# A change to a kernel

A Trainium2 kernel in raw Bass. Each change is traced through the code before it is run; then its result is given, and at the end why.

## The inputs

From the reference program:

~~~python
D_MODEL = 1024
BATCH = 1
SEQ = 512
DEPTH = 1
CHUNK = 64
EPS = 1e-6
FFN_DIM = 2816
GLA_HEADS = 4
GLA_DK = D_MODEL // 2
GLA_DV = D_MODEL
GLA_HK = GLA_DK // GLA_HEADS
GLA_HV = GLA_DV // GLA_HEADS
GLA_GK_RANK = 16
GLA_GATE_NORM = 16.0
SSM_D_INNER = 2 * D_MODEL
SSM_HEADDIM = 64
SSM_HEADS = SSM_D_INNER // SSM_HEADDIM
SSM_GROUPS = 8
SSM_HPG = SSM_HEADS // SSM_GROUPS
SSM_DSTATE = 128
SSM_CONV = 4
SSM_CONV_DIM = SSM_D_INNER + 2 * SSM_GROUPS * SSM_DSTATE
ATT_HEADS = 16
ATT_HD = D_MODEL // ATT_HEADS
ATT_W = ATT_HEADS * ATT_HD
ATT_LEFT_CHUNKS = 8
ATT_MAX_REL = 256
N_BRANCH = 3
IN_SIZES = (GLA_DK, GLA_DK, GLA_DV, GLA_DV, GLA_GK_RANK, SSM_D_INNER, SSM_CONV_DIM, SSM_HEADS, ATT_W, ATT_W, ATT_W, N_BRANCH * D_MODEL)
N_IN = sum(IN_SIZES)
kernel_name = 'hybrid_gla_ssd_chunkattn_macaron'
F32 = jnp.float32
~~~

The reference program's inputs, by name, type and shape:

~~~text
x: float32 [1, 512, 1024]
ffn1_norm: float32 [1, 1024]
ffn1_w_gate: float32 [1, 1024, 2816]
ffn1_w_up: float32 [1, 1024, 2816]
ffn1_w_down: float32 [1, 2816, 1024]
mix_norm: float32 [1, 1024]
w_in: float32 [1, 1024, 15408]
gla_w_gk: float32 [1, 16, 512]
gla_b_gk: float32 [1, 512]
gla_norm: float32 [1, 256]
ssm_conv_w: float32 [1, 4, 4096]
ssm_conv_b: float32 [1, 4096]
ssm_dt_bias: float32 [1, 32]
ssm_A_log: float32 [1, 32]
ssm_D: float32 [1, 32]
ssm_norm: float32 [1, 2048]
attn_rel_bias: float32 [1, 513, 16]
gate_bias: float32 [1, 3072]
w_branch_gla: float32 [1, 1024, 1024]
w_branch_ssm: float32 [1, 2048, 1024]
w_branch_attn: float32 [1, 1024, 1024]
w_out: float32 [1, 1024, 1024]
ffn2_norm: float32 [1, 1024]
ffn2_w_gate: float32 [1, 1024, 2816]
ffn2_w_up: float32 [1, 1024, 2816]
ffn2_w_down: float32 [1, 2816, 1024]
final_norm: float32 [1024]
~~~

## The kernel

This version passes the check below. Parts that the changes do not touch are left out, as marked.

~~~python
from contextlib import ExitStack
import numpy as np
import concourse.bass as bass
from concourse import mybir
F32 = mybir.dt.float32
F32R = mybir.dt.float32r
ALU = mybir.AluOpType
ACT = mybir.ActivationFunctionType
P = 128
T = 512
D = 1024
KT = D // P
FFN = 2816
FT = FFN // P
TT = T // P
CH = 64
NCH = T // CH
HG = 4
# ... lines 19 to 21 left out
NQ = 4
# ... lines 23 to 29 left out
LR_ROWS = 96
# ... lines 31 to 35 left out
N_GLA = N_MERGE1 + 3 * KT
N_ATT = N_GLA + 6 * HG
N_MERGE2 = N_ATT + 6 * NQ
# ... lines 39 to 45 left out
W_GLA = W_MERGE1 + 2 * KT
W_ATT = W_GLA + 6 * HG
W_MERGE2 = W_ATT + 6 * NQ
MERGE2_HEAD = ((0, 0), (0, 1), (0, 2), (1, 0), (1, 1), (1, 2), (0, 3), (1, 3))
# ... lines 50 to 53 left out
class At:
    def __init__(self, k, i=0, per=0):
        self.k, self.i, self.per = k, i, per
    def __add__(self, d):
        return At(self.k + d, self.i, self.per)
    @property
    def value(self):
        return self.k + self.per * self.i if self.per else self.k
    @property
    def slot(self):
        return self.k % RING
    @property
    def turn(self):
        return self.k // RING + ((self.per // RING) * self.i if self.per else 0)
    @property
    def free(self):
        return self.turn + 1
    @property
    def read(self):
        return self.turn + 2
ROUND = {
    "scalar": {
        "conv_begun": 4, "conv_tanh": 4, "x_copied": 1, "b_copied": 1, "decay_exp": 1, "z_tanh": 2,
        "ssm_squares": 4, "ssm_hi": 2,
        "gla_exp": 1, "gla_kt_copied": 1, "gla_r_tanh": 2, "gla_squares": 4, "gla_hi": 2,
        "att_p": 4, "att_pt_a": 4, "att_hi": 2,
    },
    "vector": {
        "conv_const": 1, "group_const": 1, "group_norm": 1, "da_masked": 1, "xdt_ready": 1, "xte_ready": 1, "cb_masked": 1,
# ... lines 83 to 96 stand in the diff
def after(name, r, j=0):
    return PER[name] * (r + 1) + j + 1
def last(name, r):
    return PER[name] * (r + 1) + PER[name] if not isinstance(r, int) or r >= 0 else PER[name]
def build(nc, a, out):
    ctx = ExitStack()
    with ctx:
        def sb(name, shape, dt=F32, stack=None):
            return (stack or ctx).enter_context(nc.sbuf_tensor(name, shape, dt))
# ... lines 106 to 113 left out
        ident = sb("ident", [P, P])
# ... lines 115 to 119 left out
        LR = sb("LR", [LR_ROWS, T], F32R)
        var4 = sb("var4", [P, TT])
        rstd4 = sb("rstd4", [P, TT])
        SC = sb("SC", [P, 24, HS])
        gconv = sb("gconv", [P, 20])
# ... lines 125 to 135 stand in the diff
        sq_pool = sb("sq_pool", [P, T], F32, r)
        sq = sb("sq", [P, 2, T], F32, r)
        diag = sb("diag", [P, TT, P], F32, r)
        HH = sb("HH", [P, FT, T], F32R, r)
        HL = sb("HL", [P, FT, T], F32R, r)
        hid = sb("hid", [P, RING, T], F32, r)
        r.close()
        r = ExitStack()
        SH = sb("SH", [P, 2 * NG, T], F32R, r)
        SL = sb("SL", [P, 2 * NG, T], F32R, r)
        w = ExitStack()
        XT = sb("XT", [P, 2, T], F32, w)
        BT = sb("BT", [P, T], F32, w)
        CT = sb("CT", [P, T], F32, w)
        CV = sb("CV", [P, 2, T], F32, w)
        TH = sb("TH", [P, 2, T], F32, w)
        ZS = sb("ZS", [P, TT, 256], F32, w)
        prep = ExitStack()
        dtv = sb("dtv", [P, T], F32, prep)
        dtw = sb("dtw", [P, 6, P], F32, prep)
        prep.close()
# ... lines 157 to 172 left out
        w = ExitStack()
# ... lines 174 to 183 left out
        w.close()
        AH = sb("AH", [P, KT, T], F32R, r)
        AL = sb("AL", [P, KT, T], F32R, r)
        merged = sb("merged", [P, KT, T], F32, r)
        w = ExitStack()
# ... lines 189 to 194 left out
        QH = sb("QH", [P, T], F32, w)
        KH = sb("KH", [P, T], F32, w)
        KT_ = sb("KT_", [P, T], F32, w)
        w.close()
        w = ExitStack()
# ... lines 200 to 216 stand in the diff
        ML = sb("ML", [P, KT, T], F32R, w)
        w.close()
        r.close()
        G = ctx.enter_context(nc.psum_tensor("G", [P, 3, T], F32))
        I01 = ctx.enter_context(nc.psum_tensor("I01", [P, 2 * T], F32))
        I2 = ctx.enter_context(nc.psum_tensor("I2", [P, T], F32))
        I34 = ctx.enter_context(nc.psum_tensor("I34", [P, 2 * T], F32))
        sems = {}
# ... lines 225 to 246 left out
        bias_landed = [sem(f"bias_landed{s}") for s in range(2)]
        bias_masked = sem("bias_masked")
# ... lines 249 to 252 left out
        def inc(ins, name):
            return ins.then_inc(sems[name], 1)
        HID0, GATE0, RES0 = 2, 1, 2
        def update(c):
            bank, k = c % 2, c // 2 % 2
            return (I01, I34)[c // 4][:, bank * T + k * 256:bank * T + (k + 1) * 256]
        def bc(ap, n):
# ... lines 260 to 265 stand in the diff
            slabs = a["slabs"]
            def load(n):
                sp.dma_start(RAW[:, n.slot:n.slot + 1, :],
                             slabs[bass.ds(n.value, 1)].rearrange("s p c -> p s c")
                             ).then_inc(slab_landed[n.slot], 16)
# ... lines 271 to 288 left out
        def _(pool):
# ... lines 290 to 325 left out
            def ffn(f):
                def tile(ft, t):
                    pool.wait_ge(gate_ready, FT * f + ft + 1)
                    nc.gpsimd.tensor_tensor(hid[:, t, :], hid[:, t, :], rms[:], ALU.mult).then_inc(gate_rms, 1)
# ... lines 330 to 360 left out
            for m in range(POOL_SQUARES):
# ... lines 362 to 364 left out
                dst = sq_pool if m else acc_pool
                nc.gpsimd.tensor_tensor(dst[:], h[:, m, :], h[:, m, :], ALU.mult).then_inc(pool_squared, 1)
                if m:
                    pool.wait_ge(pool_squared, 2 * m)
                    nc.gpsimd.tensor_tensor(acc_pool[:], acc_pool[:], sq_pool[:], ALU.add).then_inc(pool_squared, 1)
            norm(0)
            pool.wait_ge(wgk_landed, 3 * 16)
            nc.gpsimd.tensor_copy(WGK[:], wgk_raw).then_inc(wgk_split, 1)
            pool.wait_ge(wgk_split, 1)
            nc.gpsimd.tensor_tensor(WGK[32:64, :], wgk_raw[32:64, :], WGK[32:64, :].bitcast(F32),
                                    ALU.subtract).then_inc(wgk_split, 1)
# ... lines 376 to 378 left out
            for m in range(KT):
                pool.wait_ge(uh_ready, 16 + m + 1)
                nc.gpsimd.tensor_tensor(UL[:, m, :], ut[:, m % 3, :], UH[:, m, :].bitcast(F32),
                                        ALU.subtract).then_inc(ul_ready, 1)
# ... lines 383 to 393 left out
            for s in range(2):
                nc.gpsimd.memset(bias[0:CH, s, T - CH:T], MASKED).then_inc(bias_masked, 1)
# ... lines 396 to 400 left out
        def _(pe):
            for name, k in ROUND["tensor"].items():
                pe.sem_inc(sems[name], k)
            mm = nc.tensor.matmul
            def need_slab(n):
                pe.wait_ge(split_lo, n.value + 1)
            def blocks(dst, n, k0, k1, RH, RL, begin, end):
# ... lines 408 to 414 left out
            def fm(dst, n, RH, RL):
                need_slab(n)
                blocks(dst, n, 0, KT, RH, RL, True, True).then_inc(slab_done, 1)
# ... lines 418 to 444 left out
            def tm_tile(n, wn, j, thirds=range(3)):
# ... lines 446 to 448 left out
                dst = G[:, (wn + j // 2).slot, (j % 2) * 256:(j % 2 + 1) * 256]
# ... lines 450 to 503 left out
            def half(c):
                return slice(CH * (c % 2), CH * (c % 2) + CH)
# ... lines 506 to 511 left out
            def dt_sums():
# ... lines 513 to 516 left out
                for c in range(NCH):
                    dst = I2[:, 32 * (c // 2):32 * (c // 2) + 32] if c % 2 else \
# ... lines 519 to 569 left out
            def turn_back(src, dst, ready, g, done):
                pe.wait_ge(sems[ready], last(ready, g))
                for f in range(2):
                    for j in range(TT):
                        ins = nc.tensor.transpose(dst[:, f * T + j * P:f * T + (j + 1) * P],
                                                  src[:, j, f * P:(f + 1) * P], ident[:])
                inc(ins, done)
# ... lines 577 to 600 left out
            def output_part(n, wn, k0, k1, RH, RL, begin, end, block0=0):
                for which, (W, R) in enumerate(((WH, RH), (WH, RL), (WL, RH))):
                    for k in range(k0, k1):
                        b = block0 + k - k0
                        ins = mm(G[:, wn.slot, :], W[:, n.slot, b * P:(b + 1) * P], R[:, k, :],
                                 start=begin and which == 0 and k == k0, stop=end and which == 2 and k == k1 - 1)
                if end:
                    ins.then_inc(slab_done, 1)
# ... lines 609 to 650 left out
            for hd in range(HG):
                dst = (I01[:, 0:T], I01[:, T:], I34[:, 0:T], I34[:, T:])[hd]
# ... lines 653 to 662 left out
            def gla_a(hd):
# ... lines 664 to 670 left out
                for j in range(TT):
                    ins = nc.tensor.transpose(I34[:, j * P:(j + 1) * P], KT_[:, j * P:(j + 1) * P], ident[:])
                inc(ins, "gla_kt_turned")
            def gla_u(hd):
# ... lines 675 to 678 left out
                for c in range(4):
                    ins = mm(update(c), KK[half(c), c // 2, :], GV[half(c), c // 2, :],
                             start=True, stop=True)
                inc(ins, "gla_u_done")
                for c in range(4, 7):
                    ins = mm(update(c), KK[half(c), c // 2, :], GV[half(c), c // 2, :],
                             start=True, stop=True)
                inc(ins, "gla_u_done")
            def gla_o(hd):
# ... lines 688 to 690 left out
                for c in range(NCH):
                    j, s = c // 2, half(c)
                    dst = I01[s, j * 256:(j + 1) * 256]
                    mm(dst, GA[s, j, :], GV[s, j, :], start=True, stop=False)
                    ins = mm(dst, QT[:, c * CH:(c + 1) * CH], GS[:, c, :], start=False, stop=True)
                inc(ins, "gla_o_done")
            GLA_KINDS = ("fm", "tm", "fm", "tm")
            project(At(N_GLA), At(W_GLA), GLA_KINDS, {})
            pe.wait_ge(gk_dve, GK_EVICTED)
            for hd in range(HG - 1):
# ... lines 701 to 745 stand in the diff
                for k in range(begin, end):
                    if q == NQ:
                        merge2_piece(k)
                    elif k < 24:
                        n, wn = At(N_ATT + 6 * q + k // 6), At(W_ATT + 6 * q + k // 6)
                        if k % 6 == 0:
                            bank_free(wn)
                        fm_piece(G[:, wn.slot, :], n, UH, UL, k % 6)
                    else:
                        n, wn = At(N_ATT + 6 * q + 4), At(W_ATT + 6 * q + 4)
                        if k == 24:
                            bank_free(wn)
                            bank_free(wn + 1)
                        j, third = divmod(k - 24, 3)
                        tm_tile(n, wn, j, (third,))
            hd = HG - 1
            for begin, end, then in (
                    (0, 6, lambda: gla_a(hd)), (6, 10, lambda: gla_u(hd)), (10, 18, lambda: gla_o(hd)),
                    (18, 28, lambda: turn_back(GO, I34, "gla_o_ready", hd, "gla_turned"))):
                att_pieces(0, begin, end)
                then()
            att_pieces(0, 28, PIECES)
            BRANCH = ((UH, UL), (GH, GL), (UH, UL), (AH, AL))
            def merge2_part(kind, n, wn):
                output(n, wn, *BRANCH[kind])
            def merge2_piece(k):
                kind, n, wn = MERGE2_HEAD[k // 6][1], At(N_MERGE2 + k // 6), At(W_MERGE2 + k // 6)
                if k % 6 == 0:
# ... lines 774 to 793 stand in the diff
                    merge2_part(k % 4, At(N_MERGE2 + 8 + k, i, 12), At(W_MERGE2 + 8 + k, i, 12))
            fm_fresh(I01[:, 0:T], At(N_OUT), 0, (MH, ML, mh_ready, ml_ready))
            for m in range(1, KT):
                pe.wait_ge(h_updated, 8 + m + 1)
                fm(I01[:, (m % 2) * T:(m % 2 + 1) * T], At(N_OUT + m), MH, ML)
# ... lines 799 to 802 left out
        def _(act):
# ... lines 804 to 809 left out
            A = nc.scalar.activation
            def hi(n):
                if isinstance(n.value, int) and n.value >= N_SLABS:
                    return
                act.wait_ge(slab_landed[n.slot], 16 * n.turn + 16)
                if n.k >= RING:
                    act.wait_ge(slab_done, n.value - RING + 1)
                nc.scalar.copy(WH[:, n.slot, :], RAW[:, n.slot, :]).then_inc(split_hi, 1)
            def raw_hi(m, stage):
# ... lines 819 to 823 left out
                A(UH[:, bass.ds(m, 1), :].rearrange("p a t -> p (a t)"), h[:, bass.ds(m, 1), :].rearrange("p a t -> p (a t)"),
                  ACT.Copy, scale=cst[:, bass.ds((C_N1, C_NM, C_N2)[k] + m, 1)]).then_inc(uh_ready, 1)
            def square(m, k, slot, wait=True):
# ... lines 827 to 830 left out
                A(sq[:, slot, :], h[:, bass.ds(m, 1), :].rearrange("p a t -> p (a t)"), ACT.Square).then_inc(squared, 1)
# ... lines 832 to 836 left out
            def ffn(f):
                n0, nd = (N_FFN1, N_DOWN1) if f == 0 else (N_FFN2, N_DOWN2)
                act.preload_act_table_set("silu_and_others")
                def tile(ft, n, t):
# ... lines 841 to 843 left out
                    A(hid[:, t, :], hid[:, t, :], ACT.Silu).then_inc(gate_ready, 1)
# ... lines 845 to 867 left out
            def dt_exp():
                act.wait_ge(dt_dve, DT_ABS)
                A(dtw[:, 2, :], dtw[:, 1, :], ACT.Exp, scale=-1.0).then_inc(dt_act, 1)
                A(minus_a[:], cst[:, C_ALOG:C_ALOG + HS], ACT.Exp).then_inc(dt_act, 1)
            def decay_exps():
                act.wait_ge(dt_pe, 2)
                flat = SC[:].rearrange("p r h -> p (r h)")
                A(flat[:, 12 * HS:16 * HS], I01[:, T:T + 128], ACT.Exp).then_inc(dt_act, 1)
                A(flat[:, 8 * HS:12 * HS], I01[:, T + 128:T + 256], ACT.Exp).then_inc(dt_act, 1)
                for odd, src in enumerate((I01[:, T + 256:T + 384], I2[:, 0:128])):
                    A(SC[:, 16 + odd:24:2, :], src.rearrange("p (c h) -> p c h", h=HS), ACT.Exp).then_inc(dt_act, 1)
            def conv_begin(p, t, n, wn):
# ... lines 880 to 886 left out
                inc(A(CV[:, t % 2, :], XT[:, t, :] if raw else G[:, wn.slot, :], ACT.Identity,
                      bias=gconv[:, 5 * t + 4:5 * t + 5], scale=gconv[:, 5 * t + 3:5 * t + 4]), "conv_begun")
# ... lines 889 to 918 left out
            def evict_hi(src, dstH, k0, scale, turned, g, name):
                act.wait_ge(sems[turned], last(turned, g))
                for f in range(2):
                    inc(A(dstH[:, bass.ds(k0 + f, 1), :].rearrange("p a t -> p (a t)"), src[:, f * T:(f + 1) * T],
                          ACT.Copy, scale=scale[f]), name)
            ssm_norm_cols = [ggrp[:, f:f + 1] for f in range(2)]
            gla_norm_cols = [cst[:, C_GN + f:C_GN + f + 1] for f in range(2)]
            def gate_tanh(wn, slot, n, col):
                act.wait_ge(slab_done, n.value + 1)
                A(gate_th[:, slot, :], G[:, wn.slot, :], ACT.Tanh, bias=half_gate_bias[:, bass.ds(col, 1)],
                  scale=0.5).then_inc(g_free[wn.slot], 1)
# ... lines 930 to 941 left out
            for m in range(KT):
# ... lines 943 to 946 left out
                nc.scalar.copy(UH[:, m, :], ut[:, m % 3, :]).then_inc(uh_ready, 1)
            hi(At(N_SMALL + 5))
            act.wait_ge(half_bias, 1)
            def ssm_first():
# ... lines 951 to 957 left out
                nc.scalar.copy(LR[:], dtv[0:LR_ROWS, :]).then_inc(lr_split, 1)
# ... lines 959 to 989 left out
            for hd in range(HG):
                act.wait_ge(gk_dve, 2 * (hd + 1))
                A(EX[:, hd, :], EX[:, hd, :], ACT.Exp, scale=-1.0).then_inc(gk_act, 1)
                act.wait_ge(gk_act, 2 * hd + 1)
                A(EX[:, hd, :], EX[:, hd, :], ACT.Ln, bias=1.0).then_inc(gk_act, 1)
# ... lines 995 to 1012 left out
            def gla_proj(p, n, wn, inner):
                act.wait_ge(slab_done, n.value + 1)
                act.wait_ge(sems["gla_qt"], last("gla_qt", p - 1))
                nc.scalar.copy(QR[:], G[:, wn.slot, :]).then_inc(g_free[wn.slot], 1)
# ... lines 1017 to 1033 left out
                for s in range(2):
                    inc(A(GTH[:, s, :], G[:, (wn + 4 + s).slot, :], ACT.Tanh, scale=0.5), "gla_r_tanh")
                hi(n + 7)
                hi(n + 8)
                if inner is not None:
                    evict_hi(I34, GH, 2 * inner, gla_norm_cols, "gla_turned", inner, "gla_hi")
            def gla_squares(hd):
                act.wait_ge(sems["gla_o_done"], after("gla_o_done", hd))
                squares(lambda j: I01[:, j * 256:(j + 1) * 256], gla_dump, gss4, "gla_squares", hd)
            for p in range(HG):
                gla_proj(p, At(N_GLA + 6 * p), At(W_GLA + 6 * p), p - 1 if p else None)
            def load_bias(hd):
                s = hd % 2
                if hd >= 2:
                    act.wait_ge(sems["att_scored"], 16 * ((hd - 2) // 4 + 1) + 4 * ((hd - 2) % 4) + 4)
                else:
                    act.wait_ge(bias_masked, s + 1)
                act.dma_start(bias[0:CH, s, 0:T - CH], a["rel"][hd, 0:CH, 0:T - CH]).then_inc(bias_landed[s], 16)
                act.dma_start(bias[CH:P, s, :], a["rel"][hd, CH:P, :]).then_inc(bias_landed[s], 16)
            def att_out(q, t, n, wn):
                act.wait_ge(slab_done, n.value + t + 1)
                par, kind, f = q % 2, t % 2, t // 2
                act.wait_ge(sems["att_pv"], last("att_pv", q - 2) if q >= 2 else PER["att_pv"])
                dst = (AQ, AK)[kind][par][:, f, :]
                if kind == 0:
                    ins = nc.scalar.mul(dst, G[:, (wn + t).slot, :], ATT_SCALE)
                else:
                    ins = nc.scalar.copy(dst, G[:, (wn + t).slot, :])
                ins.then_inc(g_free[(wn + t).slot], 1)
            def att_v(q, n, wn):
# ... lines 1064 to 1084 stand in the diff
            load_bias(1)
            att_out(0, 0, n, wn)
            act.wait_ge(sems["gla_kt_turned"], after("gla_kt_turned", hd))
            inc(nc.scalar.copy(KK[:].rearrange("p j c -> p (j c)"), I34[:, 0:T]), "gla_kt_copied")
            hi(n + 3)
            att_out(0, 1, n, wn)
            hi(n + 4)
            att_out(0, 2, n, wn)
            hi(n + 5)
            gla_squares(hd)
            att_out(0, 3, n, wn)
            hi(n + 6)
            evict_hi(I34, GH, 2 * hd, gla_norm_cols, "gla_turned", hd, "gla_hi")
            att_v(0, n, wn)
            def merge2_part(nt, kind, n, wn, ahead=True):
                if kind in (0, 2):
                    if not isinstance(nt, int) or nt:
                        act.wait_ge(m_final if kind else m_sum, nt)
                    gate_tanh(wn, kind // 2, n, kind * KT + nt)
                if kind == 3:
                    act.wait_ge(m_final, nt + 1)
                    A(MH[:, bass.ds(nt, 1), :].rearrange("p a t -> p (a t)"),
                      merged[:, bass.ds(nt, 1), :].rearrange("p a t -> p (a t)"), ACT.Copy,
# ... lines 1108 to 1134 stand in the diff
            merge2_part(*MERGE2_HEAD[7], At(N_MERGE2 + 7), None)
            with act.Fori(0, 2) as i:
                for k in range(12):
                    merge2_part(3 * i + k // 4 + 2, k % 4, At(N_MERGE2 + 8 + k, i, 12), At(W_MERGE2 + 8 + k, i, 12))
            for m in range(KT):
                raw_hi(m, 3)
                hi(At(N_OUT + m + 3))
# ... lines 1142 to 1145 left out
        def _(dve):
# ... lines 1147 to 1155 left out
            def lo(n):
                if isinstance(n.value, int) and n.value >= N_SLABS:
                    return
                dve.wait_ge(split_hi, n.value + 1)
                V.tensor_tensor(WL[:, n.slot, :], RAW[:, n.slot, :], WH[:, n.slot, :].bitcast(F32),
                                ALU.subtract).then_inc(split_lo, 1)
            def accumulate(m, k, slot):
                dve.wait_ge(squared, 8 * k + m + 1)
                dve.wait_ge(acc_updated, RES0 + 8 * k + m)
                V.tensor_tensor(acc[:], acc[:], sq[:, slot, :], ALU.add).then_inc(acc_updated, 1)
# ... lines 1166 to 1168 left out
            def raw_lo(m, stage):
                dve.wait_ge(uh_ready, 8 * stage + m + 1)
                col = (C_N1, C_NM, None, C_N2)[stage]
                V.scalar_tensor_tensor(tile_of(UL, m), tile_of(h, m), cst[:, bass.ds(col + m, 1)],
                                       tile_of(UH, m).bitcast(F32), ALU.mult, ALU.subtract).then_inc(ul_ready, 1)
            def norm_rms(k):
                dve.wait_ge(norm_sums, k + 1)
                V.tensor_scalar(var4[:], I2[:, 0:TT], 1.0 / D, EPS, ALU.mult, ALU.add).then_inc(norm_var, 1)
# ... lines 1177 to 1179 left out
            def take_rms(k):
                dve.wait_ge(norm_bc, k + 1)
                V.tensor_copy(rms[:], I34[:, 0:T]).then_inc(rms_ready, 1)
                dve.wait_ge(rms_ready, k + 1)
            def residual(m, k, n, bank, scale):
                dve.wait_ge(slab_done, n.value + 1)
                V.scalar_tensor_tensor(tile_of(h, m), I01[:, bank * T:(bank + 1) * T], scale, tile_of(h, m),
                                       ALU.mult, ALU.add).then_inc(h_updated, 1)
            def ffn(f):
                n0, nd = (N_FFN1, N_DOWN1) if f == 0 else (N_FFN2, N_DOWN2)
                def tile(ft, n, t):
# ... lines 1191 to 1195 left out
                    V.tensor_tensor(hid[:, t, :], G[:, n.slot, :], rms[:], ALU.mult).then_inc(gate_scaled, 1)
# ... lines 1197 to 1203 left out
                    V.tensor_tensor(tile_of(HL, ft), hid[:, t, :], tile_of(HH, ft).bitcast(F32),
                                    ALU.subtract).then_inc(hl_ready, 1)
# ... lines 1206 to 1225 left out
            def dt_logits():
                v, size = dtw[:, 0, :], dtw[:, 1, :]
                dve.wait_ge(dt_pe, 1)
                V.tensor_tensor(v.rearrange("p (j h) -> p j h", h=HS),
                                I01[:, 0:128].rearrange("p (j h) -> p j h", h=HS),
                                over_tiles(cst[:, C_DTB:C_DTB + HS]), ALU.add).then_inc(dt_dve, 1)
                dve.wait_ge(dt_dve, 1)
                V.scalar_tensor_tensor(size, v, -1.0, v, ALU.mult, ALU.max).then_inc(dt_dve, 1)
            def dt_reciprocal():
                dve.wait_ge(dt_act, 1)
                V.tensor_scalar(dtw[:, 3, :], dtw[:, 2, :], 2.0, None, ALU.add).then_inc(dt_dve, 1)
                dve.wait_ge(dt_dve, 3)
                V.reciprocal(dtw[:, 5, :], dtw[:, 3, :]).then_inc(dt_dve, 1)
# ... lines 1239 to 1244 left out
            def raw_evict(t, n, wn):
                dve.wait_ge(slab_done, n.value + 1)
                V.tensor_tensor(XT[:, t, :], G[:, wn.slot, :], rms[:], ALU.mult).then_inc(g_free[wn.slot], 1)
            def norm_mixer():
# ... lines 1249 to 1258 left out
                V.tensor_tensor(dtv[:], G[:, 0, :], rms[:], ALU.mult).then_inc(g_free[0], 1)
# ... lines 1260 to 1286 left out
            def conv_taps(p, t, n, wn, taps_back=(1, 2, 3)):
                raw = isinstance(p, int) and t < 2
                cv, src = CV[:, t % 2, :], XT[:, t, :] if raw else G[:, wn.slot, :]
# ... lines 1290 to 1300 left out
            def conv_silu(p, t):
# ... lines 1302 to 1307 left out
                dst = (XT[:, 0, :], XT[:, 1, :], BT[:], CT[:])[t]
# ... lines 1309 to 1372 left out
            def evict_lo(src, dH, dL, k0, scale, hi_name, g, name):
                for f in range(2):
                    dve.wait_ge(sems[hi_name], after(hi_name, g, f))
                    inc(V.scalar_tensor_tensor(tile_of(dL, k0 + f), src[:, f * T:(f + 1) * T], scale[f],
                                               tile_of(dH, k0 + f).bitcast(F32), ALU.mult, ALU.subtract), name)
            def take_output(wn, gate_wn, n, slot, nt):
                dve.wait_ge(g_free[gate_wn.slot], gate_wn.read)
                dve.wait_ge(slab_done, n.value + 1)
                dst = gate_th[:, slot, :] if nt is None else tile_of(merged, nt)
                V.scalar_tensor_tensor(dst, gate_th[:, slot, :], 1.0, G[:, wn.slot, :],
                                       ALU.add, ALU.mult).then_inc(g_free[wn.slot], 1)
            def merge2_part(nt, kind, n, wn, gate_wn):
                if kind in (1, 3):
                    take_output(wn, gate_wn, n, kind // 2, None)
                    dve.wait_ge(g_free[wn.slot], wn.read)
                    if kind == 3:
                        dve.wait_ge(m_sum, nt + 1)
                    V.tensor_tensor(tile_of(merged, nt), tile_of(merged, nt), gate_th[:, kind // 2, :],
                                    ALU.add).then_inc(m_final if kind == 3 else m_sum, 1)
                if kind == 3:
                    dve.wait_ge(mh_ready, nt + 1)
                    V.scalar_tensor_tensor(tile_of(ML, nt), tile_of(merged, nt), 0.5, tile_of(MH, nt).bitcast(F32),
                                           ALU.mult, ALU.subtract).then_inc(ml_ready, 1)
                lo(n + 3)
            def merge2_head(k):
                nt, kind = MERGE2_HEAD[k]
                gate = MERGE2_HEAD.index((nt, kind - kind % 2))
                merge2_part(nt, kind, At(N_MERGE2 + k), At(W_MERGE2 + k), At(W_MERGE2 + gate))
# ... lines 1401 to 1414 left out
            def ssm_first():
# ... lines 1416 to 1428 left out
                V.tensor_tensor(LR[64:LR_ROWS, :], dtv[64:LR_ROWS, :], LR[64:LR_ROWS, :].bitcast(F32),
                                ALU.subtract).then_inc(lr_ready, 1)
# ... lines 1431 to 1480 left out
            for hd in range(HG):
                src = (I01[:, 0:T], I01[:, T:], I34[:, 0:T], I34[:, T:])[hd]
                V.tensor_scalar(BB[:, hd, :], src, cst[:, C_GB + hd:C_GB + hd + 1], None, ALU.add).then_inc(gk_dve, 1)
# ... lines 1484 to 1496 left out
            for hd in range(HG):
                dve.wait_ge(gk_act, 2 * hd + 2)
                V.scalar_tensor_tensor(TB[:, hd % 2, :], BB[:, hd, :], 0.0, EX[:, hd, :], ALU.min,
                                       ALU.subtract).then_inc(gk_dve, 1)
                k += 1
                dve.wait_ge(gk_dve, k)
                V.tensor_tensor_scan(BB[:, hd, :], RM[:], TB[:, hd % 2, :], 0.0, ALU.mult, ALU.add).then_inc(gk_dve, 1)
# ... lines 1504 to 1508 left out
            def gla_proj(p, n, wn, inner):
# ... lines 1510 to 1532 left out
                for s in range(2):
                    dve.wait_ge(sems["gla_r_tanh"], after("gla_r_tanh", p, s))
                    V.scalar_tensor_tensor(GR[:, 2 * s:2 * s + 2, :].rearrange("p j c -> p (j c)"), GTH[:, s, :], 1.0,
                                           G[:, (wn + 4 + s).slot, :], ALU.add,
# ... lines 1537 to 1539 left out
                if inner is not None:
                    evict_lo(I34, GH, GL, 2 * inner, gla_norm_cols, "gla_hi", inner, "gla_lo")
            def gla_a_chain(hd):
                dve.wait_ge(sems["gla_a_done"], after("gla_a_done", hd))
                inc(V.tensor_tensor(GA[:], I2[:, 0:256].rearrange("p (j t) -> p j t", t=CH),
                                    causal[:].unsqueeze(1).to_broadcast([P, TT, CH]), ALU.mult), "gla_a_masked")
                for c in range(7):
# ... lines 1547 to 1550 left out
                    inc(V.scalar_tensor_tensor(GS[:, c + 1, :], GS[:, c, :], EL[:, c:c + 1], u, ALU.mult, ALU.add),
                        "gla_chain")
            def gla_out(hd):
                dve.wait_ge(sems["gla_squares"], last("gla_squares", hd))
                inc(V.tensor_scalar(var4[:], gss4[:], 4.0 / 256, 4 * EPS, ALU.mult, ALU.add), "gla_var")
                dve.wait_ge(sems["gla_rstd"], last("gla_rstd", hd))
                dve.wait_ge(sems["gla_turned"], last("gla_turned", hd - 1))
                for j in range(TT):
                    inc(V.scalar_tensor_tensor(GO[:, j, :], I01[:, j * 256:(j + 1) * 256], rstd4[:, j:j + 1],
# ... lines 1560 to 1597 stand in the diff
            lo(At(N_ATT + 4))
            lo(At(N_ATT + 5))
# ... lines 1600 to 1628 stand in the diff
                for k in range(12):
                    wn = At(W_MERGE2 + 8 + k, i, 12)
                    merge2_part(3 * i + k // 4 + 2, k % 4, At(N_MERGE2 + 8 + k, i, 12), wn, wn + (-(k % 2)))
            clear_acc(2)
# ... lines 1633 to 1640 left out
            for m in range(KT):
                V.scalar_tensor_tensor(h[:, m, :], h[:, m, :], cst[:, C_NF + m:C_NF + m + 1], I34[:, 0:T],
# ... lines 1643 to 1647 left out
P_OFF = {3: 0, 2: 512, 0: 896, 1: 1024}
PT_OFF = {0: 0, 1: 512, 3: 896, 2: 1024}
# ... lines 1650 to 1670 left out
    for at in (0, 32, 64):
# ... lines 1672 to 1735 left out
~~~

## The check

Each version is built for the chip and then run in the instruction-level simulator with its race detector on. The run must end, and the outputs must be finite and agree with the reference within bounds. A version can fail by a data race, a semaphore race, a deadlock, NaN or inf, wrong values, a read of memory that it has not written, or a refusal by the build. The simulator fills memory that was never written with NaN and refuses most reads of bytes that still belong to an earlier tile. The race detector takes semaphore waits and drains, with what follows from them, as order. Queue order serves between TensorE's matmuls and transposes, except in the row-tile case below; on another engine it does not order a compute instruction's write after an earlier compute instruction's read, whatever the distance. It also counts as data races, when nothing orders them, two engines on one PSUM bank and 32-partition quadrant, reads included; two matmuls from different row tiles of one tiling mode into one bank and quadrant; and two Pool instructions in which different Q7 cores both read or both write the same 16 partitions, the cores being counted from each operand's start partition. A wait on an engine's compute instruction covers its earlier compute instructions. Most reads of SBUF or PSUM bytes last written under another tensor's name are refused, padding included.

## Change 1, to the kernel above

~~~diff
--- before.py
+++ after.py
@@ -83,14 +83,14 @@
         "m_ready": 1, "conv_done": 4, "ssm_chain": 13, "ssm_y": 4, "ssm_var": 1, "ssm_scaled": 4, "ssm_lo": 2,
         "gla_t": 2, "gla_qh": 1, "gla_qt": 1, "gla_kh": 1, "gla_a_masked": 1, "gla_chain": 7, "gla_var": 1,
         "gla_o_ready": 4, "gla_lo": 2,
-        "att_scored": 16, "att_neg": 4, "att_recip": 4, "att_pt_b": 8, "att_o": 4, "att_lo": 2,
+        "att_scored": 16, "att_neg": 4, "att_recip": 4, "att_scaled": 16, "att_pt_b": 6, "att_lo": 2,
     },
     "gpsimd": {"xd_ready": 1, "ssm_rstd": 1, "gla_rstd": 1},
     "tensor": {
         "xb_turned": 1, "seg_done": 1, "cb_done": 1, "u_done": 2, "intra_done": 1, "inter_done": 1,
         "ssm_turned": 1,
         "gla_a_done": 1, "gla_kt_turned": 1, "gla_u_done": 2, "gla_o_done": 1, "gla_turned": 1,
-        "att_s": 4, "att_turned": 4, "att_pv": 4, "att_o_turned": 1,
+        "att_s": 2, "att_s_mid": 2, "att_turned": 4, "att_pv": 2,
     },
 }
 PER = {name: k for sems in ROUND.values() for name, k in sems.items()}
@@ -125,11 +125,16 @@
         ggrp = sb("ggrp", [P, 6])
         gsc = sb("gsc", [P, 24, HPG])
         minus_a = sb("minus_a", [P, HS])
-        ut = sb("ut", [P, 3, T])
+        early = ExitStack()
+        ut = sb("ut", [P, 3, T], F32, early)
         gate_th = ut
         wgk_raw = ut[0:LR_ROWS, 2, :]
-        WGK = sb("WGK", [LR_ROWS, 512], F32R)
-        rms = sb("rms", [P, T])
+        WGK = sb("WGK", [LR_ROWS, 512], F32R, early)
+        rms = sb("rms", [P, T], F32, early)
+        early.close()
+        sb("gates_kept", [P, 2, T])
+        bias = sb("bias", [P, 2, T])
+        AV = [sb("AV0", [P, 2, 256]), None]
         r = ExitStack()
         acc = sb("acc", [P, T], F32, r)
         acc_pool = sb("acc_pool", [P, T], F32, r)
@@ -200,17 +205,16 @@
         AQ, AK = [None, None], [None, None]
         AQ[0] = sb("AQ0", [P, 2, T], F32, w)
         AK[0] = sb("AK0", [P, 2, T], F32, w)
-        AV = sb("AV", [P, TT, 256], F32, w)
-        bias = sb("bias", [P, 2, T], F32, w)
+        AV[1] = sb("AV1", [P, 2, 256], F32, w)
         AQ[1] = sb("AQ1", [P, 2, T], F32, w)
         AK[1] = sb("AK1", [P, 2, T], F32, w)
-        PR = sb("PR", [P, 1280], F32, w)
-        PT = sb("PT", [P, 1280], F32, w)
-        AO = sb("AO", [P, TT, 256], F32, w)
-        mx = sb("mx", [P, TT], F32, w)
-        ngm = sb("ngm", [P, TT], F32, w)
-        rs = sb("rs", [P, TT], F32, w)
-        rc = sb("rc", [P, TT], F32, w)
+        PR = sb("PR", [P, 2, 1280], F32, w)
+        PT = sb("PT", [P, 2, 2 * T], F32, w)
+        PT2 = sb("PT2", [P, 2, 256], F32, w)
+        mx = sb("mx", [P, 2, TT], F32, w)
+        ngm = sb("ngm", [P, 2, TT], F32, w)
+        rs = sb("rs", [P, 2, TT], F32, w)
+        rc = sb("rc", [P, 2, TT], F32, w)
         w.close()
         w = ExitStack()
         MH = sb("MH", [P, KT, T], F32R, w)
@@ -260,6 +264,10 @@
             return ap.unsqueeze(len(ap.shape)).to_broadcast(list(ap.shape) + [n])
         def over_tiles(ap):
             return ap.unsqueeze(1).to_broadcast([P, TT, HS])
+        def head_psum(e, col, width):
+            if col < 2 * T:
+                return (I01, I34)[e][:, col:col + width]
+            return I2[:, 256 * e + col - 2 * T:256 * e + col - 2 * T + width]
         block = ctx.enter_context(nc.Block())
         @block.sync
         def _(sp):
@@ -701,45 +709,48 @@
                 project(At(N_GLA + 6 * (hd + 1)), At(W_GLA + 6 * (hd + 1)), GLA_KINDS, {
                     0: lambda: gla_a(hd), 1: lambda: gla_u(hd), 4: lambda: gla_o(hd),
                     8: lambda: turn_back(GO, I34, "gla_o_ready", hd, "gla_turned")})
-            def att_s(q, e):
-                f, s, par = e // 2, slice(CH * (e % 2), CH * (e % 2) + CH), q % 2
-                if e == 0:
+            def att_s(q, f):
+                par = q % 2
+                if f == 0:
                     for t in range(4):
                         bank_read(At(W_ATT + 6 * q + t))
                     if q == 0:
                         pe.wait_ge(sems["gla_lo"], last("gla_lo", HG - 1))
-                pe.wait_ge(sems["att_o"], after("att_o", q, e - 1))
-                for i in (3, 2, 0, 1):
-                    dst = {3: I01[:, 0:512], 2: I01[:, 512:896], 0: I01[:, 896:1024], 1: I2[:, 0:256]}[i]
-                    ins = mm(dst, AQ[par][s, f, i * P:(i + 1) * P], AK[par][s, f, 0:(i + 1) * P],
-                             start=True, stop=True)
+                pe.wait_ge(sems["att_lo"], after("att_lo", q, f - 1))
+                for e, i in ((1, 1), (0, 3), (1, 3), (0, 2), (1, 2), (0, 1), (1, 0), (0, 0)):
+                    s = half(e)
+                    if (e, i) == (0, 1):
+                        pe.wait_ge(sems["att_s_mid"], after("att_s_mid", q, f))
+                    ins = mm(head_psum(e, P_OFF[i], (i + 1) * P), AQ[par][s, f, i * P:(i + 1) * P],
+                             AK[par][s, f, 0:(i + 1) * P], start=True, stop=True)
+                    if (e, i) == (1, 1):
+                        inc(ins, "att_s_mid")
                 inc(ins, "att_s")
-            def att_turn(q, e):
-                pe.wait_ge(sems["att_p"], after("att_p", q, e))
-                if q == 0 and e == 0:
-                    pass
-                elif e == 0:
-                    pe.wait_ge(sems["att_lo"], last("att_lo", q - 1))
-                else:
-                    pe.wait_ge(sems["att_pt_b"], after("att_pt_b", q, 2 * (e - 1) + 1))
-                    pe.wait_ge(sems["att_pt_a"], after("att_pt_a", q, e - 1))
-                for i in range(TT):
-                    for b in range(i + 1):
-                        col = PT_OFF[b] + (i - b) * P
-                        dst = I34[:, col:col + P] if b != 2 else I2[:, 256 + (i - b) * P:256 + (i - b + 1) * P]
-                        ins = nc.tensor.transpose(dst, PR[:, P_OFF[i] + b * P:P_OFF[i] + (b + 1) * P], ident[:])
+            def turn_blocks(e, blocks):
+                for b in blocks:
+                    for i in range(b, TT):
+                        ins = nc.tensor.transpose(head_psum(e, PT_OFF[b] + (i - b) * P, P),
+                                                  PR[:, e, P_OFF[i] + b * P:P_OFF[i] + (b + 1) * P], ident[:])
+                return ins
+            def att_turn(q, f, e):
+                pe.wait_ge(sems["att_scaled"], 16 * (q + 1) + 8 * f + 4 * e + 4)
+                ins = turn_blocks(e, (0, 1, 3))
+                if e == 1:
+                    turn_blocks(0, (2,))
+                    ins = turn_blocks(1, (2,))
                 inc(ins, "att_turned")
-            def att_pv(q, e):
-                if e == 0:
+            def att_pv(q, f):
+                if f == 0:
                     for t in (4, 5):
                         bank_read(At(W_ATT + 6 * q + t))
-                pe.wait_ge(sems["att_pt_a"], after("att_pt_a", q, e))
-                pe.wait_ge(sems["att_pt_b"], after("att_pt_b", q, 2 * e + 1))
-                for i in range(TT):
-                    for b in range(i + 1):
-                        col = PT_OFF[b] + (i - b) * P
-                        ins = mm(I01[:, i * CH:(i + 1) * CH], PT[:, col:col + P], AV[:, b, e * CH:(e + 1) * CH],
-                                 start=b == 0, stop=b == i)
+                pe.wait_ge(sems["att_pt_a"], after("att_pt_a", q, 2 * f + 1))
+                pe.wait_ge(sems["att_pt_b"], after("att_pt_b", q, 3 * f + 2))
+                for b in range(TT):
+                    for e in range(2):
+                        src = PT2[:, e, :] if b == 2 else PT[:, e, PT_OFF[b]:PT_OFF[b] + (TT - b) * P]
+                        hd = 2 * f + e
+                        ins = mm(I01[half(e), b * P:T], AV[b // 2][:, b % 2, hd * CH:(hd + 1) * CH], src,
+                                 start=b == 0, stop=b == TT - 1)
                 inc(ins, "att_pv")
             PIECES = 36
             def att_pieces(q, begin, end):
@@ -774,20 +785,22 @@
                     bank_free(wn)
                 fm_piece(G[:, wn.slot, :], n, *BRANCH[kind], k % 6)
             for q in range(NQ):
-                for e in range(4):
-                    att_s(q, e)
-                    att_pieces(q + 1, 9 * e, 9 * e + 6)
-                    att_turn(q, e)
-                    att_pieces(q + 1, 9 * e + 6, 9 * e + 8)
-                    att_pv(q, e)
-                    att_pieces(q + 1, 9 * e + 8, 9 * e + 9)
-                turn_back(AO, I34, "att_o", q, "att_o_turned")
+                for f in range(2):
+                    k = 18 * f
+                    att_s(q, f)
+                    att_pieces(q + 1, k, k + 8)
+                    att_turn(q, f, 0)
+                    att_pieces(q + 1, k + 8, k + 11)
+                    att_turn(q, f, 1)
+                    att_pieces(q + 1, k + 11, k + 14)
+                    att_pv(q, f)
+                    att_pieces(q + 1, k + 14, k + 18)
             n, wn = At(N_MERGE2 + 6), At(W_MERGE2 + 6)
             bank_free(wn)
             need_slab(n)
-            output_part(n, wn, 0, KT - 2, AH, AL, True, False)
+            output_part(n, wn, 0, KT - 1, AH, AL, True, False)
             pe.wait_ge(sems["att_lo"], last("att_lo", NQ - 1))
-            output_part(n, wn, KT - 2, KT, AH, AL, False, True, KT - 2)
+            output_part(n, wn, KT - 1, KT, AH, AL, False, True, KT - 1)
             merge2_part(MERGE2_HEAD[7][1], n + 1, wn + 1)
             with pe.Fori(0, 2) as i:
                 for k in range(12):
@@ -1064,21 +1077,24 @@
                 act.wait_ge(slab_done, n.value + 6)
                 act.wait_ge(sems["att_pv"], last("att_pv", q - 1))
                 for s in range(2):
-                    nc.scalar.copy(AV[:, 2 * s:2 * s + 2, :].rearrange("p j c -> p (j c)"),
+                    nc.scalar.copy(AV[s][:].rearrange("p j c -> p (j c)"),
                                    G[:, (wn + 4 + s).slot, :]).then_inc(g_free[(wn + 4 + s).slot], 1)
                 hi(n + 7)
                 hi(n + 8)
-            def att_exp(q, e):
-                act.wait_ge(sems["att_neg"], after("att_neg", q, e))
+            def att_exp(q, f, e):
+                act.wait_ge(sems["att_neg"], after("att_neg", q, 2 * f + e))
                 for i in range(TT):
                     o = P_OFF[i]
-                    ins = A(PR[:, o:o + (i + 1) * P], PR[:, o:o + (i + 1) * P], ACT.Exp, bias=ngm[:, i:i + 1],
-                            accum_out=rs[:, i:i + 1])
+                    ins = A(PR[:, e, o:o + (i + 1) * P], PR[:, e, o:o + (i + 1) * P], ACT.Exp, bias=ngm[:, e, i:i + 1],
+                            accum_out=rs[:, e, i:i + 1])
                 inc(ins, "att_p")
-            def att_pt(q, e):
-                act.wait_ge(sems["att_turned"], after("att_turned", q, e))
-                act.wait_ge(sems["att_pv"], after("att_pv", q, e - 1))
-                inc(nc.scalar.copy(PT[:, 0:T], I34[:, 0:T]), "att_pt_a")
+            def att_pt(q, f, e):
+                act.wait_ge(sems["att_turned"], after("att_turned", q, 2 * f + e))
+                act.wait_ge(sems["att_pv"], after("att_pv", q, f - 1))
+                inc(nc.scalar.copy(PT[:, e, 0:T], (I01, I34)[e][:, 0:T]), "att_pt_a")
+            def att_hi(q, f):
+                act.wait_ge(sems["att_pv"], after("att_pv", q, f))
+                inc(nc.scalar.copy(AH[:, 2 * q + f, :], I01[:, 0:T]), "att_hi")
             hd = HG - 1
             n, wn = At(N_ATT), At(W_ATT)
             load_bias(0)
@@ -1108,27 +1124,33 @@
                       scale=0.5).then_inc(mh_ready, 1)
                 if ahead:
                     hi(n + 3)
+            def att_ahead(q, t):
+                n, wn = At(N_ATT + 6 * (q + 1)), At(W_ATT + 6 * (q + 1))
+                if q + 1 < NQ:
+                    att_out(q + 1, t, n, wn)
+                    hi(n + t + 3)
+                else:
+                    merge2_part(*MERGE2_HEAD[t], At(N_MERGE2 + t), At(W_MERGE2 + t))
             for q in range(NQ):
-                n, wn = At(N_ATT + 6 * (q + 1)), At(W_ATT + 6 * (q + 1))
-                for e in range(4):
-                    att_exp(q, e)
-                    if 4 * q + e + 2 < 16:
-                        load_bias(4 * q + e + 2)
-                    if q + 1 < NQ:
-                        att_out(q + 1, e, n, wn)
-                        if e == 2:
-                            hi(n + 5)
-                    att_pt(q, e)
-                    if q + 1 < NQ:
-                        if e != 2:
-                            hi(n + e + 3)
+                for f in range(2):
+                    for e in range(2):
+                        att_exp(q, f, e)
+                    for e in range(2):
+                        if 4 * q + 2 * f + e + 2 < 16:
+                            load_bias(4 * q + 2 * f + e + 2)
+                    att_ahead(q, 3 * f)
+                    for e in range(2):
+                        att_pt(q, f, e)
+                    if f == 0:
+                        att_ahead(q, 1)
+                        att_hi(q, 0)
+                        att_ahead(q, 2)
+                    elif q + 1 < NQ:
+                        att_hi(q, 1)
+                        att_v(q + 1, At(N_ATT + 6 * (q + 1)), At(W_ATT + 6 * (q + 1)))
                     else:
-                        merge2_part(*MERGE2_HEAD[e], At(N_MERGE2 + e), At(W_MERGE2 + e))
-                if q + 1 < NQ:
-                    att_v(q + 1, n, wn)
-                else:
-                    merge2_part(*MERGE2_HEAD[4], At(N_MERGE2 + 4), At(W_MERGE2 + 4))
-                evict_hi(I34, AH, 2 * q, (1.0, 1.0), "att_o_turned", q, "att_hi")
+                        att_ahead(q, 4)
+                        att_hi(q, 1)
             hi(At(N_MERGE2 + 8))
             merge2_part(*MERGE2_HEAD[6], At(N_MERGE2 + 6), None)
             merge2_part(*MERGE2_HEAD[5], At(N_MERGE2 + 5), At(W_MERGE2 + 5), False)
@@ -1560,38 +1582,43 @@
                                                GR[:, j, :], ALU.mult, ALU.mult), "gla_o_ready")
             for p in range(HG):
                 gla_proj(p, At(N_GLA + 6 * p), At(W_GLA + 6 * p), p - 1 if p else None)
-            def att_score(q, e):
-                hd = 4 * q + e
-                s = hd % 2
-                dve.wait_ge(sems["att_s"], after("att_s", q, e))
-                dve.wait_ge(bias_landed[s], 32 * (hd // 2 + 1))
-                dve.wait_ge(bias_masked, s + 1)
-                dve.wait_ge(sems["att_turned"], after("att_turned", q, e - 1))
-                for k, i in enumerate((3, 2, 0, 1)):
-                    src = {3: I01[:, 0:512], 2: I01[:, 512:896], 0: I01[:, 896:1024], 1: I2[:, 0:256]}[i]
+            def att_score(q, f, e):
+                hd = 4 * q + 2 * f + e
+                dve.wait_ge(sems["att_s"], after("att_s", q, f))
+                dve.wait_ge(bias_landed[e], 32 * (hd // 2 + 1))
+                dve.wait_ge(bias_masked, e + 1)
+                dve.wait_ge(sems["att_turned"], after("att_turned", q, 2 * f + e - 2))
+                for i in (3, 2, 0, 1):
                     o, wd = P_OFF[i], (i + 1) * P
-                    inc(V.tensor_tensor_reduce(out=PR[:, o:o + wd], in0=src, in1=bias[:, s, T - wd:T], scale=1.0,
-                                               scalar=-3.0e38, op0=ALU.add, op1=ALU.max,
-                                               accum_out=mx[:, i:i + 1]), "att_scored")
-                dve.wait_ge(sems["att_scored"], 16 * (q + 1) + 4 * e + 4)
-                dve.wait_ge(sems["att_p"], after("att_p", q, e - 1))
-                inc(V.tensor_scalar(ngm[:], mx[:], -1.0, None, ALU.mult), "att_neg")
-            def att_pt(q, e):
-                dve.wait_ge(sems["att_p"], after("att_p", q, e))
-                dve.wait_ge(sems["att_o"], after("att_o", q, e - 1))
-                inc(V.reciprocal(rc[:], rs[:]), "att_recip")
-                dve.wait_ge(sems["att_turned"], after("att_turned", q, e))
-                dve.wait_ge(sems["att_pv"], after("att_pv", q, e - 1))
-                inc(V.tensor_copy(PT[:, T:2 * T], I34[:, T:2 * T]), "att_pt_b")
-                inc(V.tensor_copy(PT[:, 2 * T:2 * T + 256], I2[:, 256:512]), "att_pt_b")
-            def att_out(q, e):
-                dve.wait_ge(sems["att_recip"], after("att_recip", q, e))
-                if e == 0:
-                    dve.wait_ge(sems["att_o_turned"], last("att_o_turned", q - 1))
-                dve.wait_ge(sems["att_pv"], after("att_pv", q, e))
-                inc(V.tensor_tensor(AO[:, :, e * CH:(e + 1) * CH],
-                                    I01[:, 0:256].rearrange("p (j c) -> p j c", c=CH), bc(rc[:], CH), ALU.mult),
-                    "att_o")
+                    inc(V.tensor_tensor_reduce(out=PR[:, e, o:o + wd], in0=head_psum(e, o, wd), in1=bias[:, e, T - wd:T],
+                                               scale=1.0, scalar=-3.0e38, op0=ALU.add, op1=ALU.max,
+                                               accum_out=mx[:, e, i:i + 1]), "att_scored")
+                dve.wait_ge(sems["att_scored"], 16 * (q + 1) + 8 * f + 4 * e + 4)
+                dve.wait_ge(sems["att_p"], after("att_p", q, 2 * f + e - 2))
+                inc(V.tensor_scalar(ngm[:, e, :], mx[:, e, :], -1.0, None, ALU.mult), "att_neg")
+            def att_scale(q, f, e):
+                dve.wait_ge(sems["att_p"], after("att_p", q, 2 * f + e))
+                inc(V.reciprocal(rc[:, e, :], rs[:, e, :]), "att_recip")
+                dve.wait_ge(sems["att_recip"], after("att_recip", q, 2 * f + e))
+                for i in range(TT):
+                    o, wd = P_OFF[i], (i + 1) * P
+                    inc(V.tensor_scalar(PR[:, e, o:o + wd], PR[:, e, o:o + wd], rc[:, e, i:i + 1], None, ALU.mult),
+                        "att_scaled")
+            def att_pt(q, f, e):
+                dve.wait_ge(sems["att_turned"], after("att_turned", q, 2 * f + e))
+                dve.wait_ge(sems["att_pv"], after("att_pv", q, f - 1))
+                inc(V.tensor_copy(PT[:, e, T:2 * T], (I01, I34)[e][:, T:2 * T]), "att_pt_b")
+                if e == 1:
+                    inc(V.tensor_copy(PT2[:].rearrange("p e c -> p (e c)"), I2[:]), "att_pt_b")
+            def att_lo(q, f):
+                dve.wait_ge(sems["att_hi"], after("att_hi", q, f))
+                inc(V.tensor_tensor(AL[:, 2 * q + f, :], I01[:, 0:T], AH[:, 2 * q + f, :].bitcast(F32), ALU.subtract),
+                    "att_lo")
+            def att_ahead(q, t):
+                if q + 1 < NQ:
+                    lo(At(N_ATT + 6 * (q + 1) + t + 3))
+                else:
+                    merge2_head(t)
             hd = HG - 1
             lo(At(N_ATT + 3))
             gla_a_chain(hd)
@@ -1600,29 +1627,27 @@
             gla_out(hd)
             lo(At(N_ATT + 6))
             evict_lo(I34, GH, GL, 2 * hd, gla_norm_cols, "gla_hi", hd, "gla_lo")
-            lo(At(N_ATT + 7))
-            lo(At(N_ATT + 8))
             for q in range(NQ):
                 n = At(N_ATT + 6 * (q + 1))
-                for e in range(4):
-                    att_score(q, e)
-                    if q and e == 0:
-                        evict_lo(I34, AH, AL, 2 * q - 2, (1.0, 1.0), "att_hi", q - 1, "att_lo")
-                    if q + 1 < NQ and e == 2:
-                        lo(n + 5)
-                    att_pt(q, e)
-                    if q + 1 < NQ:
-                        if e != 2:
-                            lo(n + e + 3)
+                for f in range(2):
+                    att_score(q, f, 0)
+                    if f == 0:
+                        lo(n + 1)
                     else:
-                        merge2_head(e)
-                    att_out(q, e)
-                if q + 1 < NQ:
-                    lo(n + 7)
-                    lo(n + 8)
-                else:
-                    merge2_head(4)
-            evict_lo(I34, AH, AL, 2 * NQ - 2, (1.0, 1.0), "att_hi", NQ - 1, "att_lo")
+                        att_ahead(q, 2)
+                    att_score(q, f, 1)
+                    if f == 0:
+                        lo(n + 2)
+                    att_scale(q, f, 0)
+                    att_scale(q, f, 1)
+                    att_pt(q, f, 0)
+                    att_ahead(q, 3 * f)
+                    att_pt(q, f, 1)
+                    if f == 0:
+                        att_ahead(q, 1)
+                    elif q + 1 == NQ:
+                        att_ahead(q, 4)
+                    att_lo(q, f)
             for k in range(5, 8):
                 merge2_head(k)
             with dve.Fori(0, 2) as i:
~~~

### Trace

1. The hunks in order.
 - ROUND: `att_scaled` 16 and `att_s_mid` 2 are new. `att_o` and `att_o_turned` go. `att_pt_b` becomes 6, `att_s` 2, `att_pv` 2.
 - SBUF: `ut`, `WGK` and `rms` go on a closed stack. `gates_kept`, `bias` and `AV0` overlay them.
 - Attention stack: `AV1` replaces `AV`. PR, PT and the statistics gain a head index, PT2 is new, AO goes.
 - `head_psum` gives head 0 I01 plus I2[0:256], and head 1 I34 plus I2[256:512].
 - PE: heads run in pairs, PV is written directly in transposed form into I01, and the last merge split moves from 6 to 7.
 - ACT and DVE: AH and AL come from I01, and the slab and merge work is re-interleaved.

2. Overlay bytes. `ut` is 0..6143, `WGK` 6144..8191, `rms` 8192..10239. `gates_kept` is 0..4095, `bias` 4096..8191, `AV0` 8192..10239, so nothing grows. The printed merge2 uses of `gate_th` take `kind // 2`, slots 0 and 1, under `gates_kept`. Is a late `rms` or `WGK` reader hit? WGK serves the gate projection before the GLA heads; printed `rms` readers are the FFNs, `raw_evict` and the mixer norm. FFN2 rereads `rms` only after `take_rms` rewrites it. The Pool waits ahead of the bias memsets are left out, and the diff does not alter them. Previously those bytes lay over GLA-stage storage.

3. The attention stack's tensors came to 38976 bytes: 6 × 4096 for AQ0, AK0, AV, bias, AQ1 and AK1, 2 × 5120, 4096 for AO, and 64. It becomes 8192 + 2048 + 8192 + 10240 + 8192 + 2048 + 128 = 39040, a growth of 64 bytes in tensor sizes. The full total cannot be formed. AQ0 and AK0 keep their offsets, and AV1 takes the first half of the old AV. AQ1 and PR are first written after `att_s(0, 0)`, which waits for the last `gla_lo`.

4. Counts. Each q gives 16 scores, 4 negs, 4 recips, 16 scales, 2 × 3 `att_pt_b`, 2 `att_lo`, 2 `att_hi`, 4 turns and 2 PVs, all matching ROUND. `after("att_pt_b", q, 3 * f + 2)` at q=0, f=0 is 9, which is 6 preset plus 3. `after("att_turned", 0, -2)` is 3, met by the preset 4. At q=1 it is 7, the turn of head 2 of q=0.

5. Row tiles in `att_s`. Head 0 uses rows 0..63 and head 1 rows 64..127. Bank I2 gets (1,1) first and (0,1) later. Is that pair unordered? No: (1,1) carries `att_s_mid`, and (0,1) is preceded by `after("att_s_mid", q, f)`, 3 at the first trip and 10 at the last. I01 gets only head 0 and I34 only head 1.

6. Transposes. Head 0's b=2 block is turned under e=1, after head 0's `att_turned`. Can DVE overwrite PR[:, 0] too early, since `att_score` waits only for head 0's increment? It also waits `att_s` of the new pair, issued by PE after that transpose, and a wait on an engine's compute instruction covers its earlier compute instructions. The write of I2 follows head 1's scaling, so both score reads of I2 are finished.

7. Banks during the copies. After turn 0, ACT reads I01 bank 0 and DVE bank 1, while PE writes I34 and I2. After turn 1, ACT reads the low half of I34, and DVE the high half and I2. I34[T:2T] is fully written (384 for b=1, 128 for b=3), and I2 is filled by two heads of 256. The later PV write to I01 bank 0 waits for both `att_pt_a` and all three `att_pt_b`.

8. PV. For b=0 the output is 64 × 512 with start; b=1..3 write columns 128:, 256:, 384: without start. Does one head's start clear the other's bits? The Trainium skill's PSUM page limits the clear to the quadrants written: 0-1 against 2-3. Later blocks therefore add where bits are set. Only columns 384: receive `stop`, and that page says last_mm has no observable effect. Causal coverage is right: key block b feeds queries from b*128 onward. Operands are 128 × 64 stationary and at most 512 moving columns, legal.

9. Normalisation moved to PR rows before the turn: `rc[:, e, i:i+1]` is per query, so values agree. AH index 2q+f with rows `half(e)` matches head 4q+2f+e.

10. Same-engine hazards on DVE and ACT. `mx` is rewritten after the `ngm` read through att_neg, ACT, `att_p`. `rc` is rewritten after the scale reads through att_scaled, PE, `att_turned`. `rs` is rewritten by ACT only after a later `att_neg`, which covers the reciprocal. `ngm` waits for `att_p` of the same e. PT and PT2 wait for the prior `att_pv`. AL reads AH after `att_hi`, and the next `att_s` waits for `att_lo`, closing both I01 reads.

11. Bias. `load_bias(hd)` waits for the scores of hd-2, and the score waits for 32*(hd//2+1) on slot e. Both DMAs of a head must land in full; e equals hd%2.

12. Deadlock, q=0, n = N_ATT+6. DVE had done lo(n). lo(n+1) and lo(n+2) now sit between scores and need hi from `att_v(0)`, already issued. PE pieces 0..7 complete slab n, so ACT's `att_out(1, 0)` proceeds and hi(n+3) frees DVE's lo(n+3) after `att_pt(0)`. Slab n+1 ends at piece 11, before PV, and feeds hi(n+4). Slab n+2 ends at 17, feeding hi(n+5); DVE reaches lo(n+5) after its first score of f=1. Piece 24 needs banks t=1 and 2, both evicted in f=0, and slabs n+4 and n+5, both split before the scaling that turn 0 needs. lo(n+6) follows `att_out(1, 3)`, whose slab ends at piece 23. No cycle.

13. The last q. M0 gate, M1 take and M2 gate fall in f=0; ACT's M3 waits `m_sum` 1, produced by DVE head 1 there. Piece 24 (M4) needs M1's bank, taken. M4 ends at piece 29, before PV, so hi(M7) and take 4 proceed; M5 at piece 30 needs M2's bank, free. M6 blocks 0..6 read AH/AL[0..6]: index 6 is q=3, f=0, whose `att_lo` was waited for in `att_s(3, 1)`. Block 7 waits for 10.

14. AV. `att_v(q+1)` waits for `last("att_pv", q)`, which is 4 at q=0: both PVs. Its column slices span 256 as `AV[b // 2][:, b % 2, ...]`, matching the two copies.

15. No fault is found. The riskiest new access is the pair of row tiles into bank I2, closed by the `att_s_mid` wait. What remains open is the hidden Pool wait before the bias memset over WGK and `ut` slot 2, and the unseen space total. The forecast is that the version should pass.

Verdict before the run: it passes the check (chance of passing: 85 in 100).

### Result

The version passed the check. It also gave the right result on a Trainium2 chip.

## Why change 1 passed

A near version failed with a data race:

~~~text
PsumBankConflict: PSUM bank conflict (core 0): PE WRITE(I2) and the earlier PE WRITE(I2) both use PSUM bank 5, partitions 0-31, and nothing orders them: the earlier instruction is PE instruction #5693 and engine PE is only synchronized with PE instructions through #5628. PSUM collision: two Tensor Engine matmuls from different row tiles (stationary operands at SBUF partitions 64 and 0, tiling mode 64x128) write the same PSUM bank quadrant (partitions 0-127 and 0-127) without ordering. The PE array runs different row tiles of one tiling mode concurrently; on trn2 this is NRT error 1004 (PSUM_COLLISION) at 4 or more fp32 columns per matmul and silently wrong sums at 1-2 columns.
[cut]
~~~

From that version to this one:

~~~diff
--- before.py
+++ after.py
@@ -91,5 +91,5 @@
         "ssm_turned": 1,
         "gla_a_done": 1, "gla_kt_turned": 1, "gla_u_done": 2, "gla_o_done": 1, "gla_turned": 1,
-        "att_s": 2, "att_turned": 4, "att_pv": 2,
+        "att_s": 2, "att_s_mid": 2, "att_turned": 4, "att_pv": 2,
     },
 }
@@ -720,6 +720,10 @@
                 for e, i in ((1, 1), (0, 3), (1, 3), (0, 2), (1, 2), (0, 1), (1, 0), (0, 0)):
                     s = half(e)
+                    if (e, i) == (0, 1):
+                        pe.wait_ge(sems["att_s_mid"], after("att_s_mid", q, f))
                     ins = mm(head_psum(e, P_OFF[i], (i + 1) * P), AQ[par][s, f, i * P:(i + 1) * P],
                              AK[par][s, f, 0:(i + 1) * P], start=True, stop=True)
+                    if (e, i) == (1, 1):
+                        inc(ins, "att_s_mid")
                 inc(ins, "att_s")
             def turn_blocks(e, blocks):
~~~

The easiest place to break is bank I2, shared by the two heads of a pair. In `att_s`, head 1 uses stationary rows 64 to 127 and head 0 rows 0 to 63. By `P_OFF[1]` = 1024, (1,1) writes I2[256:512] and (0,1) writes I2[0:256]: disjoint columns, same bank and quadrants. The skill's PSUM page says that two TensorE writes from different row tiles of one tiling mode into one bank and quadrant raise PSUM_COLLISION, and the tensor page that row tiles run concurrently, so queue order does not serve.

Here `inc(ins, "att_s_mid")` sits on (1,1) itself, and `pe.wait_ge(sems["att_s_mid"], after("att_s_mid", q, f))` stands before (0,1). The preset is 2 and the targets run from 3 to 10, so each wait needs its own pair's increment. The other scores keep head 0 in I01 and head 1 in I34.

The near version lacks only these lines and the ROUND entry. Its message names stationary partitions 64 and 0, mode 64x128, both writing I2; the earlier write is PE instruction #5693, while PE was synchronised with its own instructions only through #5628. That is (1,1) followed by (0,1), likely in the first pair. The four matmuls issued between them gave no order. The near version's chip behaviour is not run; this version was right on the chip.

The trace in hindsight. The forecast was right. Step 5 decided it, naming the I2 pair and the wait, with targets 3 and 10 that recount correctly. 

Recounted: the stack's tensor sizes of 38976 against 39040 bytes, the 10240-byte overlay, the `att_pt_b` target 9, the `att_turned` targets 3 and 7, the `att_lo` waits 9 and 10, and `att_pv` 4.

Step 2 left the Pool wait before the bias memset open, and its placing of the old `bias` over GLA storage rests on left-out allocations. Step 12 takes the bank reuse from a RING value and a `bank_free` body that are not printed. The pass settles the space total, and in the simulator the memset order and the absence of a deadlock.

To carry over. When two heads on different stationary row halves come to share a PSUM bank, list the bank of every matmul in issue order, and for each cross-half pair of one tiling mode on one bank and quadrant find a completion increment on the first or on a later PE compute instruction and a wait for it before the second, or an explicit drain between the two, even when the columns are disjoint.
